# A change to a kernel

A Trainium2 kernel in raw Bass. Each change is traced through the code before it is run; then its result is given, and at the end why.

## The inputs

From the reference program:

~~~python
D_MODEL = 1024
BATCH = 1
SEQ = 512
DEPTH = 2
DEC_BATCH = 8
DEC_SEQ = 16
PAST_LEN = 512
CHUNK = 64
QBLOCK = 128
N_A = DEPTH // 2
N_B = DEPTH - N_A
H_A = 4
DK_A = D_MODEL // 2 // H_A
DV_A = D_MODEL // H_A
KD_A = H_A * DK_A
VD_A = H_A * DV_A
GATE_RANK = 16
GATE_TAU = 16.0
IN_A = 2 * KD_A + 2 * VD_A + GATE_RANK
H_B = 8
NOPE = 128
ROPE = 64
V_B = D_MODEL // H_B
VD_B = H_B * V_B
Q_LORA = 384
KV_LORA = 256
IN_B = Q_LORA + VD_B
ROPE_BASE = 10000.0
EPS = 1e-6
kernel_name = "yoco_gla_mla_streaming_step"
_drawn_inputs = setup_inputs
def setup_inputs(seed: int = 0) -> dict:
    key = jax.random.key(seed)
    ks = jax.random.split(key, 24)
    f32 = jnp.float32
    def w(k, shape, fan_in):
        return jax.random.normal(k, shape, f32) * (fan_in ** -0.5)
    def g(k, shape):
        return 1.0 + 0.05 * jax.random.normal(k, shape, f32)
    return {
        "x_prompt": jax.random.normal(ks[0], (BATCH, SEQ, D_MODEL), f32),
        "x_sample": jax.random.normal(ks[1], (DEC_BATCH, DEC_SEQ, D_MODEL), f32),
        "state_gla": jax.random.normal(ks[2], (N_A, DEC_BATCH, H_A, DK_A, DV_A), f32),
        "cache_ckv": jax.random.normal(ks[3], (DEC_BATCH, PAST_LEN, KV_LORA), f32),
        "cache_krope": jax.random.normal(ks[4], (DEC_BATCH, PAST_LEN, ROPE), f32),
        "a_norm_pre": g(ks[5], (N_A, D_MODEL)),
        "a_w_in": w(ks[6], (N_A, D_MODEL, IN_A), D_MODEL),
        "a_w_gate2": w(ks[7], (N_A, GATE_RANK, KD_A), GATE_RANK),
        "a_b_gate": 0.1 * jax.random.normal(ks[8], (N_A, KD_A), f32),
        "a_head_norm": g(ks[9], (N_A, VD_A)),
        "a_w_out": w(ks[10], (N_A, VD_A, D_MODEL), VD_A),
        "a_norm_post": g(ks[11], (N_A, D_MODEL)),
        "kv_norm": g(ks[12], (D_MODEL,)),
        "kv_w_down": w(ks[13], (D_MODEL, KV_LORA + ROPE), D_MODEL),
        "kv_latent_norm": g(ks[14], (KV_LORA,)),
        "kv_w_uk": w(ks[15], (KV_LORA, H_B * NOPE), KV_LORA),
        "kv_w_uv": w(ks[16], (KV_LORA, VD_B), KV_LORA),
        "b_norm_pre": g(ks[17], (N_B, D_MODEL)),
        "b_w_in": w(ks[18], (N_B, D_MODEL, IN_B), D_MODEL),
        "b_q_norm": g(ks[19], (N_B, Q_LORA)),
        "b_w_uq": w(ks[20], (N_B, Q_LORA, H_B * (NOPE + ROPE)), Q_LORA),
        "b_w_out": w(ks[21], (N_B, VD_B, D_MODEL), VD_B),
        "b_norm_post": g(ks[22], (N_B, D_MODEL)),
    }
def setup_inputs(seed=0):
    import zlib
    import numpy as np
    out = dict(_drawn_inputs(seed))
    spreads = {}
    factors = {}
    for name, (base, spread) in spreads.items():
        noise = np.random.default_rng([zlib.crc32(name.encode()), seed]).standard_normal(out[name].shape)
        drawn = base * np.exp(spread * noise) if base else spread * noise
        out[name] = __import__('jax').numpy.asarray(drawn.astype(out[name].dtype))
    for name, factor in factors.items():
        out[name] = (out[name] * factor).astype(out[name].dtype)
    return out
~~~

## The kernel

This version passes the check below. Parts that the changes do not touch are left out, as marked.

~~~python
import concourse.bass as bass
from concourse import mybir
from contextlib import ExitStack
P = 128
D = 1024
KD = D // P
SEQ = 512
SB, SL = 8, 16
PAST = 512
NP = SEQ // P
NT = NP + 1
TOK = NT * P
HALF = TOK // 2
HA, DK, DV = 4, 128, 256
RANK = 16
HB, NOPE, ROPE, VB = 8, 128, 64, 128
RH = ROPE // 2
QL, KL = 384, 256
KQ, KC = QL // P, KL // P
EPS = 1e-6
NEG = -float(2 ** 120)
SCALE = (NOPE + ROPE) ** -0.5
PIECE = 1024
NSTAGE = 4
NBANK = 4
VG = DV + RANK
EARLY_GATE = 2
def columns(sizes):
    out, at = {}, 0
    for name, n in sizes:
        out[name] = (at, at + n)
        at += n
    return out, at
CONST, NCONST = columns((("ident", P), ("mask_p", P), ("mask_s", P), ("parity", 2), ("cos", NT * RH), ("sin", NT * RH)))
CONST_R, NCONST_R = columns((("cum_p", P + 2), ("cum_s", P + 2), ("early", P), ("late", P), ("ones", P), ("others", 2 * P)))
def slabs():
    def halves(w, base, gain):
        return [[(w, k, k + 4, base, 256, gain)] for k in (0, 4)]
    def nope(h):
        return ("b_w_uq", 0, KQ, h * (NOPE + ROPE), NOPE, "b_q_norm"), ("kv_w_uk", 0, KC, h * NOPE, NOPE, None)
    def head(h):
        return *nope(h), ("w_ukT", h, h + 1, 0, KL, None)
    out = {"v0g": [[("v0g", 2 * j, 2 * j + 2, 0, VG, None)] for j in range(KD // 2)]}
    for h in range(HA):
        qk = [[("a_w_in", 0, KD, h * DK, DK, None)], [("a_w_in", 0, KD, (HA + h) * DK, DK, None)]]
        v, g = (halves("a_w_in", base + h * DV, None) for base in (2 * HA * DK, 2 * HA * DK + HA * DV))
        for name, x in ((("g", h), g), (("qk", h), qk)) if h == 0 else ((("qk", h), qk), (("v", h), v), (("g", h), g)):
            out[name] = x
    for s in range(4):
# ... lines 50 to 66 left out
SLABS = slabs()
SLAB_NO = {name: n for n, name in enumerate(SLABS)}
SLAB_AT = {name: n % 2 for name, n in SLAB_NO.items()}
HALF_AT = {name: 0 for name in SLABS}
SLAB_AT["v0g"] = 3
PITCH = {name: 2 * VG if name == "v0g" else PIECE for name in SLABS}
# ... lines 73 to 78 left out
def halves_of(name):
    return {(SLAB_AT[name], HALF_AT[name] + i) for i in range(1 if name[0] in ("uvn", "hd") else 2)}
def slabs_before():
    held, out = {}, {}
    for name in SLABS:
        out[name] = list(dict.fromkeys(held[at] for at in sorted(halves_of(name)) if at in held))
        held.update((at, name) for at in halves_of(name))
    return out
BEFORE = slabs_before()
def steps():
    out = []
    def load(name):
        out.extend(("piece", name, j) for j in range(len(SLABS[name])))
    for k in range(KD):
        out += [("xk", k)]
        if k % 2 == 0:
            out += [("piece", "v0g", k // 2)]
        out += [("xq", k), ("vx", k)]
        if k == KD - 2:
            out += [("gw",)]
    out += [("rq",), ("gf",), ("gfl",)]
    out += [("vg", i) for i in range(3)]
    load(("g", 0))
    out += [("g0", 0), ("glT",), ("const",), ("g0", 1)]
    for t in range(NT):
        out += [("z", t)]
    load(("qk", 0))
    out += [("ln",), ("g0", 2), ("lg", 0), ("lg", 1), ("lgh", 0), ("qp", 0), ("lg", 2), ("lgh", 1), ("lg", 3), ("lgh", 2), ("kp", 0), ("c", 0),
            ("lg", 4), ("lgh", 3), ("c", 1), ("lgh", 4), ("c", 2), ("c", 3), ("c", 4)]
    out += [("lds", 0), ("g0", 3)]
    for h in range(HA):
        last = h + 1 == HA
        if h:
            out += [("e", h), ("qp", h), ("q", h)]
        else:
            out += [("em",), ("k", h)]
        if h:
            out += [("k", h), ("qlo", h), ("klo", h)]
            load(("g", h))
            out += [("v", h)]
        out += [("kT", h)]
        if h:
            out += [("vs", h)]
        else:
            out += [("e", h), ("q", h), ("qlo", h), ("klo", h)]
        out += [("sc", h)]
        if not h:
            load(("qk", h + 1))
            out += [("sclo", h), ("U", h), ("g0", 4), ("Slo", h), ("stp", h)]
        else:
            out += [("sclo", h), ("U", h), ("Slo", h), ("stp", h)]
            load(("wo", "A", 0) if last else ("qk", h + 1))
            out += [("gl", t) for t in range(EARLY_GATE)] if last else [("gt", h), ("gts", h)]
        out += [("os", h), ("Us", h, 0), ("Us", h, 1), ("sts", h)]
        if last:
            out += [("o", h), ("ldr",)]
            for t in range(EARLY_GATE, NT):
                out += [("gl", t), ("oT", t - EARLY_GATE)]
            out += [("oT", t) for t in range(NT - EARLY_GATE, NT)]
            load(("wo", "A", 1))
        else:
            load(("v", h + 1))
            out += [("o", h), ("lds", h + 1)]
    project_out(out, load, "A")
    latent_layer(out, load)
    project_out(out, load, "B")
    return out
# ... lines 146 to 196 left out
def prompt_heads(out, load):
    for h in range(-1, HB):
# ... lines 199 to 212 left out
        elif h == 4:
            out += [("piece", ("wo", "B", 0), 0)]
        elif h == 5:
            out += [("ct", 0), ("cr", 0)]
        elif h == 6:
            out += [("ct", 1), ("cr", 1), ("ss", 0), ("cs", 0)]
def samples(out, load):
    for b in range(SB):
# ... lines 221 to 229 left out
        if b == 4:
            out += [("piece", ("wo", "B", 0), 1)]
        if b in (5, 6):
            out += [("y0", b - 5), ("piece", "uv", b - 5)]
        if b == SB - 1:
            load(("wo", "B", 1))
# ... lines 236 to 238 left out
PARTS = {
    "const": ("sp", "act"), "piece": ("sp", "pool", "act", "dve"), "lds": ("sp",), "sts": ("sp",), "stp": ("sp",), "ldr": ("sp",),
    "och": ("sp",), "y0": ("pe", "act", "dve"), "oy": ("sp",), "keep": ("sp",), "ldk": ("sp",), "yt": ("pe", "act"), "xk": ("act", "dve"), "xq": ("act", "pool"), "vx": ("pe",), "rq": ("pe", "dve", "pool"), "gw": ("act", "dve"),
    "gf": ("dve", "act"), "gfl": ("dve",), "vg": ("act", "dve"), "glT": ("pe", "act"), "g0": ("pe", "act", "dve"), "kp": ("pe", "act"), "em": ("act",), "xT": ("pe", "act", "dve"),
    "z": ("pe", "dve", "act"), "ln": ("act",), "lg": ("dve",), "lgh": ("act", "dve"), "qp": ("pe",), "rs": ("act",), "c": ("pe", "act"), "e": ("act",),
    "q": ("dve", "act"), "k": ("pe", "dve", "act"), "qlo": ("dve",), "klo": ("dve",),
    "v": ("pe", "act", "dve"), "vs": ("pe", "act", "dve"), "kT": ("pe", "act", "dve"), "sc": ("pe", "dve", "act"),
    "sclo": ("dve",), "gt": ("pe", "act", "dve"), "gts": ("pe", "act", "dve"), "U": ("pe", "dve", "act"),
    "Slo": ("dve",), "os": ("pe", "act", "pool", "dve"), "o": ("pe", "act", "pool", "dve"), "Us": ("pe", "dve"),
    "oT": ("pe", "act", "dve"), "y": ("pe", "act", "dve"), "ys": ("pe", "act", "dve"), "r": ("pool", "dve"),
    "rx": ("pool", "dve"), "lc": ("pe", "act", "dve"), "lcn": ("pool", "dve"), "gl": ("pe", "act", "dve"),
    "cn": ("act", "dve"), "cT": ("pe", "act", "dve"), "qa": ("pe", "act", "dve"), "qas": ("pe", "act", "dve"),
    "kq": ("pe", "act", "dve"), "kqs": ("pe", "act", "dve"), "qs": ("pool", "dve"), "gb": ("pe", "act", "dve"),
    "qT": ("pe", "act", "dve"), "qr": ("pe", "dve"), "qrT": ("pe", "act", "dve"), "qn": ("pe", "act", "dve"),
    "N": ("dve",), "Oh": ("act", "dve"), "cx": ("pe", "act", "dve"), "soh": ("act", "dve"), "kh": ("pe", "act", "dve"), "vh": ("pe", "act", "dve"), "qabs": ("pe", "act", "dve"),
    "S": ("pe", "dve", "act"), "T": ("pe", "act", "dve"), "O": ("pe", "dve"), "ct": ("sp", "act", "dve"),
    "cr": ("sp", "act", "pool"), "ss": ("pe", "dve", "act"), "cs": ("sp", "act", "pool"),
    "st": ("pe", "act", "dve"), "sv": ("pe", "dve"), "so": ("pe", "dve"),
}
def parts(step):
    if step == ("xq", 0):
        return ("act",)
    if step == ("qp", 0):
        return ("pe", "act")
    if step == ("k", 0):
        return ("dve", "act")
    if step[0] == "piece" and not any(w[5] for w in SLABS[step[1]][step[2]]):
        return ("sp", "act", "dve")
    return PARTS[step[0]]
LAST_READER = {k: [e for e in p if e in ("act", "dve")][-1] for k, p in PARTS.items() if "pe" in p and len(p) > 1}
LAST_READER.update({k: "dve" for k in ("k", "sc", "U")})
LAST_READER["S"] = LAST_READER["ss"] = "act"
LAST_READER["z"] = LAST_READER["vg"] = "dve"
STEPS = steps()
assert len(set(STEPS)) == len(STEPS)
STAGED = [s for s in STEPS if s[0] in ("piece", "ct", "cr", "cs")]
STAGED_NO = {s: n for n, s in enumerate(STAGED)}
assert [s[1:] for s in STAGED if s[0] == "piece"] == [(name, j) for name, pieces in SLABS.items() for j in range(len(pieces))]
def stage_counts():
    count, out = [0] * NSTAGE, []
    for n, step in enumerate(STAGED):
        windows = SLABS[step[1]][step[2]] if step[0] == "piece" else [("cache", 0, 1)]
        for w, k0, k1, *_ in windows:
            count[n % NSTAGE] += 16 * (k1 - k0 if w == "uq_rope" else 1)
        out.append(count[n % NSTAGE])
    return out
STAGE_COUNT = stage_counts()
def count_parts():
    at = {e: {} for e in ("pe", "act", "dve", "pool")}
    for s in STEPS:
        for e in at.keys() & set(parts(s)):
            at[e][s] = len(at[e]) + 1
    return at
AT = count_parts()
def read_out(step):
    if step in (("qp", 0), ("kp", 0)):
        return "act", *step
    if step[0] in ("yt", "qp"):
        return "dve", {"yt": "r", "qp": "q"}[step[0]], *step[1:]
    return LAST_READER[step[0]], *step
BANKED = [("vg", i) for i in range(3)] + [s for s in STEPS if "pe" in PARTS[s[0]] and s[0] not in ("vx", "rq") and s != ("k", 0)]
BANK_NO = {s: n for n, s in enumerate(BANKED)}
USERS = {"v0g": ("vx", KD - 1), "kvc": ("lc", NT - 1), "ql0": ("qas",), "kq": ("kqs",), "uqr": ("qr", NT - 1), "uv": ("so",)}
for _h in range(HA):
    USERS["qk", _h] = ("k", _h) if _h else ("kp", 0)
    if _h:
        USERS["v", _h] = ("vs", _h)
    USERS["g", _h] = ("g0", NT - 1) if not _h else ("gts", _h) if _h + 1 < HA else ("gl", NT - 1)
for _ph in "AB":
    for _s in range(4):
        USERS["wo", _ph, _s] = ("ys", _ph, _s) if _s < 3 else ("yt", _ph, NT - 1)
for _s in range(4):
    USERS["gb", _s] = ("gb", _s, 1)
for _h in range(HB):
# ... lines 313 to 315 left out
STAT = {}
# ... lines 317 to 321 left out
NSTAT = max(b for _, b in STAT.values())
UNITS = ((3, 0), (2, 1))
KEY_UNITS = ((0, 3), (1, 2))
def program(nc, dram, outs):
    fp32, fp32r = mybir.dt.float32, mybir.dt.float32r
    ALU, ACT, AX = mybir.AluOpType, mybir.ActivationFunctionType, mybir.AxisListType
    MUL, ADD, SUB = ALU.mult, ALU.add, ALU.subtract
    (y_prompt, y_sample, st_prompt, st_sample, ckv_prompt, krope_prompt, ckv_sample, krope_sample) = outs
    kept = nc.dram_tensor("kept_rows", (P, NT, D), fp32, kind="Internal").ap()
# ... lines 331 to 338 left out
    with ctx:
        def sem(name):
            return ctx.enter_context(nc.semaphore(name))
        place = [-(-nc.sbuf_base // 64) * 64]
        def sb(name, shape, dt=fp32):
            size = 2 if dt == mybir.dt.bfloat16 else 4
            for n in shape[1:]:
                size *= n
            at = place[0]
            place[0] += -(-size // 32) * 32
            assert place[0] <= nc.sbuf_usable_end, (name, place[0], nc.sbuf_usable_end)
            return nc.alloc_sbuf_tensor_at(name, shape, dt, offset=at)
        def pair(name, shape):
            return sb(name + "_hi", shape, fp32r), sb(name + "_lo", shape, fp32r)
        def raw(ap):
            return ap.bitcast(fp32)
        def over(ap, n):
            return ap.unsqueeze(2).to_broadcast([ap.shape[0], ap.shape[1], n])
        def times(ap, n):
            return ap.unsqueeze(1).to_broadcast([ap.shape[0], n, ap.shape[1]])
        stage = [sb(f"stage{i}", [P, PIECE]) for i in range(NSTAGE)]
        slab_at = [place[0] + 8 * PIECE * i for i in range(4)]
        slab = {i: pair(f"slab{i}", [P, 2 * PIECE]) for i in range(2)}
        const = sb("const", [P, NCONST])
        const_r = sb("const_r", [P, NCONST_R], fp32r)
        gain = {n: sb("gain_" + n, [P, k]) for n, k in
# ... lines 365 to 372 left out
        rows_at = place[0]
        rows = sb("rows", [P, NT, D])
        gate_at = place[0]
        gate3 = sb("gate3", [P, HA * DK], fp32r)
# ... lines 377 to 438 left out
        thb = sb("thb", [P, TOK])
        flat_rows = rows[:, :, :].rearrange("p t d -> p (t d)")
        qln = flat_rows[:, 0:NT * QL].rearrange("p (t n) -> p t n", n=QL)
        gateT = flat_rows.rearrange("p (h n) -> p h n", n=TOK)
# ... lines 443 to 472 left out
        def put(at, name, shape, dt=fp32):
            place[0] = at
            return sb(name, shape, dt)
# ... lines 476 to 486 left out
        assert place[0] <= block_at[3]
        place[0] = block_at[4]
        slab[2] = pair("slab2", [P, 2 * PIECE])
        assert place[0] <= phase_at
        pb = [ctx.enter_context(nc.psum_tensor(f"bank{i}", [P, 2, 512], fp32)) for i in range(NBANK)]
        flat = [b[:, :, :].rearrange("p a n -> p (a n)") for b in pb]
        def cst(name, p=P):
            a, b = CONST[name]
            return const[0:p, a:b]
        def cst_r(name, p=P):
            a, b = CONST_R[name]
            return const_r[0:p, a:b]
        ident = cst("ident")
        def rotary_to(t, p):
            return qS[p, :, t * P:(t + 1) * P] if t < NP else qS_s[p, :, :, :].rearrange("p b h n -> p h b n")
        def rotary_from(row, t):
            v = row[0:ROPE, :].rearrange("p (h n) -> p h n", n=P)
            return v if t < NP else v.rearrange("p h (b n) -> p h b n", n=SL)
        def first_raw(kind):
            return rows[:, 4 if kind == "qp" else 3, D - TOK:D]
        def first_gate(t):
            return th0[:, t, :] if t < 3 else th1[:, :] if t < 4 else Em[:, 0:DV]
        def late_gate(t):
            return Em[:, t * DV:(t + 1) * DV] if t < EARLY_GATE else th[:, (t - EARLY_GATE) * DV:(t - EARLY_GATE + 1) * DV]
        def latent_to(i, t):
            return cT[i][:, :, t * P:(t + 1) * P] if t < NP else cT_s[i][:, :, :]
        def values_to(g, i, t):
            return vN[:, 4:HB, i, t, :] if g == 0 else vN[:, 0:4, i, t, :]
        def by_stream(x, h):
            return x.rearrange("p k b (h n) -> p k b h n", n=SL)[:, :, :, h, :]
        def S1(name, src=None, t=None):
            a, b = STAT[name]
            src = stat if src is None else src
            return src[:, a:b] if t is None else src[:, a + t:a + t + 1]
        done = {"pe": sem("tensor_done"), "act": sem("scalar_done"), "dve": sem("vector_done"), "pool": sem("gpsimd_done")}
        act_own, dve_own, pool_own = sem("scalar_own"), sem("vector_own"), sem("gpsimd_own")
        consts_in, const_r_in, x_in, gains_in = sem("consts_in"), sem("const_r_in"), [sem(f"x{k}_in") for k in range(KD)], sem("gains_in")
        first_gain_in = sem("first_gain_in")
# ... lines 525 to 528 left out
        def after(eng, who, *step):
            eng.wait_ge(done[who], AT[who][step])
        def before_bank(eng, step):
            n = BANK_NO[step]
            if n >= NBANK:
                after(eng, *read_out(BANKED[n - NBANK]))
            return pb[n % NBANK], flat[n % NBANK]
        def banks(step):
            n = BANK_NO[step] % NBANK
            return pb[n], flat[n]
        def weights(name):
            at = HALF_AT[name] * PIECE
            return [x[:, at:] for x in slab[SLAB_AT[name]]]
        def value(h):
            return vN[:, (h + 4) % HB, :, :, :]
        def spot(n, i):
            _kind, name, j = STAGED[n]
            _w, k0, k1, _c0, cols, _g = SLABS[name][j][i]
            if name == "kq":
                wide = sum(w[4] for w in SLABS[name][j])
                at = sum(w[4] for w in SLABS[name][j][:i])
                return stage[n % NSTAGE][:, 0:(k1 - k0) * wide].rearrange("p (k n) -> p k n", n=wide)[:, :, at:at + cols]
            at = sum((w[2] - w[1]) * w[4] for w in SLABS[name][j][:i])
            return stage[n % NSTAGE][:, at:at + (k1 - k0) * cols].rearrange("p (k n) -> p k n", n=cols)
        def staged_as(kind, step):
            x = stage[STAGED_NO[step] % NSTAGE]
            if kind == "cr":
                return x[:, 0:PAST]
            return x[:, :].rearrange("p (k n) -> p k n", n=PAST if kind == "ct" else KL)
        def used(name, j):
            return sum((w[2] - w[1]) * w[4] for w in SLABS[name][j])
        block = ctx.enter_context(nc.Block())
        @block.sync
        def _(sp):
            def load_stage(n):
                step = STAGED[n]
                if n >= NSTAGE:
                    old = STAGED[n - NSTAGE]
                    after(sp, parts(old)[-1], *old)
                if step[0] != "piece":
                    b, m = step[1], PAST if step[0] == "cr" else KC * PAST
                    source = {"ct": "ckvT", "cr": "kropeT", "cs": "cache_ckv"}[step[0]]
# ... lines 571 to 588 left out
            def load_x(k):
                sp.dma_start(x_raw[:, k, :], dram["xT"][:, k, :]).then_inc(x_in[k], 16)
# ... lines 591 to 593 left out
            for k in range(1, KD):
                load_x(k)
                if k % 2 == 0:
                    load_stage(k // 2)
            sp.dma_start(const[:, :], dram["const"]).then_inc(consts_in, 16)
            sp.dma_start(gate_raw[:, :], dram["gate3"]).then_inc(gate_in, 16)
            for n, g in gain.items():
                if n != "a_norm_pre":
                    sp.dma_start(g[:, :], dram[n]).then_inc(gains_in, 16)
            for step in STEPS:
# ... lines 604 to 606 left out
                if step in STAGED_NO:
                    n = STAGED_NO[step] + NSTAGE
                    if n < len(STAGED):
                        load_stage(n)
                elif kind == "const":
                    sp.dma_start(const_raw[:, :], dram["const_r"]).then_inc(const_r_in, 16)
                elif kind == "lds":
# ... lines 614 to 622 left out
                elif kind == "sts":
                    h = step[1]
                    after(sp, "dve", "Us", h, 1)
                    sp.dma_start(st_sample[0, :, h].rearrange("b k v -> k b v"), st_s[:, :, :]).then_inc(state_out, 16)
                elif kind == "stp":
                    h = step[1]
                    after(sp, "dve", "U", h)
# ... lines 630 to 664 left out
            def link(ins):
                own[0] += 1
                ins.then_inc(pool_own, 1)
                pool.wait_ge(pool_own, own[0])
            def rms(name, width, count, factor=1.0):
                s, r = S1(name), S1(name, stat2)
                link(pool.tensor_scalar(r, s, 1.0 / width, EPS, MUL, ADD))
                if factor == 1.0:
                    return pool.tensor_tensor(r, r, minus_half[:, 0:count], ALU.pow)
                link(pool.tensor_tensor(r, r, minus_half[:, 0:count], ALU.pow))
                return pool.tensor_scalar(r, r, factor, None, MUL)
# ... lines 676 to 747 left out
        def _(act):
            def copy(out, in_):
                return act.activation(out, in_, ACT.Copy)
            act.wait_ge(first_gain_in, 16)
            for step in STEPS:
# ... lines 753 to 758 left out
                bank, row = banks(step) if step in BANK_NO else (None, None)
                if kind == "const":
                    act.wait_ge(const_r_in, 16)
                    last = copy(const_r[:, :], const_raw[:, :])
                elif kind == "piece":
                    _, name, j = step
                    n = STAGED_NO[step]
# ... lines 766 to 779 left out
                elif kind == "gw":
                    act.wait_ge(gate_in, 16)
                    last = copy(gate3[:, :], gate_raw[:, :])
                elif kind == "gf":
                    act.wait_ge(ones_set, 2)
                    last = copy(gl3[:, :, :].rearrange("p t (g n) -> p t g n", n=32)[:, :, 0:2, 0:RANK],
                                glf[:, :, :].unsqueeze(2).to_broadcast([P, NT, 2, RANK]))
                elif kind == "glT":
                    last = copy(glT3[:, :], row[:, 0:TOK])
                elif kind == "vg":
                    act.wait_ge(done["pool"], AT["pool"][("rq",)])
                    for t in range(2 * step[1], min(2 * step[1] + 2, NT)):
                        last = act.activation(vv[0][:, t, :], bank[:, t % 2, 0:DV], ACT.Copy, scale=S1(("rr",), stat2, t))
                elif kind == "g0":
                    t = step[1]
                    if t > 3:
# ... lines 796 to 807 left out
                    v = bank[:, :, 0:2 * (P + 2)].rearrange("p a (h n) -> p a h n", n=P + 2)
                    copy(cumT[:, :, t * P:(t + 1) * P].rearrange("p (a h) n -> p a h n", a=2), v[:, :, :, 0:P])
                    last = copy(decay[:, :, t:t + 1].rearrange("p (a h) n -> p a h n", a=2), v[:, :, :, P:P + 1])
                elif kind == "e":
                    h = step[1]
                    if h:
                        after(act, "dve", "k", h - 1)
                        after(act, "dve", "Us", h - 1, 1)
                    if h == 1:
                        after(act, "dve", "g0", 4)
                    act.activation(Ep[:, :], cumT[:, h, :], ACT.Exp)
                    if h:
                        act.activation(Em[:, :], cumT[:, h, :], ACT.Exp, scale=-1.0)
                    last = act.activation(eB[:, :], decay[:, h, :], ACT.Exp)
                elif kind == "em":
                    after(act, "dve", "g0", 2)
                    last = act.activation(Em[:, :], cumT[:, 0, :], ACT.Exp, scale=-1.0)
                elif kind in ("qp", "kp"):
                    last = copy(first_raw(kind).rearrange("p (a n) -> p a n", a=2), bank[:, :, 0:HALF])
                elif kind == "q":
                    last = copy(qT[0][:, :], tmp[:, :])
                elif kind == "k":
                    last = copy(kT[0][:, :], kt[:, :])
                elif kind == "sc":
                    last = copy(scT[0][:, :], tmp[:, :])
                elif kind == "v":
                    for t in range(NP):
                        last = act.activation(vv[0][:, t, :], row[:, t * DV:(t + 1) * DV], ACT.Copy, scale=S1(("rr",), stat2, t))
                elif kind == "gl":
                    t = step[1]
                    if t < EARLY_GATE:
                        after(act, "dve", "k", HA - 1)
                    else:
                        after(act, "dve", "Slo", HA - 1)
                        act.wait_ge(final_out, 16 * HA)
                    last = act.activation(late_gate(t), bank[:, 0, 0:DV], ACT.Tanh, scale=S1(("rh",), stat2, t))
                elif kind == "vs":
# ... lines 845 to 847 left out
                elif kind == "gt":
                    h = step[1]
                    if h:
                        after(act, "dve", "Slo", h)
                        act.wait_ge(final_out, 16 * (h + 1))
                    for t in range(NP):
# ... lines 854 to 900 left out
                elif kind == "gb":
                    _, s, j = step
                    after(act, "dve", *(("gb", s, 0) if j else ("gb", s + 1, 1) if s < 3 else ("kqs",)))
                    last = act.activation(thb[:, :].rearrange("p (a n) -> p a n", a=2), bank[:, :, 0:HALF], ACT.Tanh, scale=0.5)
                elif kind == "qrT":
                    t = step[1]
# ... lines 907 to 909 left out
                elif kind == "qn":
                    last = copy(qN[0][:, :].rearrange("p (a n) -> p a n", a=2), bank[:, :, 0:HALF])
                elif kind == "kh":
                    last = copy(kN[0][:, :], bank[:, 0, :])
# ... lines 914 to 969 left out
        def _(dve):
            own = [0]
            def link(ins):
                own[0] += 1
                ins.then_inc(dve_own, 1)
                dve.wait_ge(dve_own, own[0])
            def tt(out, a, b, op):
                return dve.tensor_tensor(out, a, b, op)
            def low(lo, full, hi):
                return dve.tensor_tensor(lo, full, raw(hi), SUB)
            def split_parity():
                for own, v in zip(v_own, vv):
                    ins = tt(own[:, :, :], times(raw(v[:, NP, :]), 2), over(cst("parity"), DV), MUL)
                return ins
            def rotate(out, src, tables, scratch):
                cos, sin = tables
                m = src.shape[1]
                t1, t2 = (scratch[:, i * m * RH:(i + 1) * m * RH].rearrange("p (m n) -> p m n", n=RH) for i in range(2))
                a, b = src[:, :, 0:RH], src[:, :, RH:ROPE]
                tt(t1, a, cos, MUL)
                link(tt(t2, b, sin, MUL))
                link(tt(out[:, :, 0:RH], t1, t2, SUB))
                tt(t1, b, cos, MUL)
                link(tt(t2, a, sin, MUL))
                return tt(out[:, :, RH:ROPE], t1, t2, ADD)
            dve.wait_ge(first_gain_in, 16)
            for step in STEPS:
# ... lines 997 to 1001 left out
                bank, row = banks(step) if step in BANK_NO else (None, None)
                if kind == "piece":
                    _, name, j = step
                    m = used(name, j)
# ... lines 1006 to 1008 left out
                elif kind == "xk":
                    k = step[1]
                    last = dve.scalar_tensor_tensor(hat[1][:, k, :], x_raw[:, k, :], gain["a_norm_pre"][:, k:k + 1], raw(hat[0][:, k, :]), MUL, SUB)
                elif kind == "rq":
                    last = dve.tensor_scalar(S1(("r",), stat2), banks(("vg", 2))[0][:, 1, 0:NT], 1.0 / D, EPS, MUL, ADD)
                elif kind == "gw":
                    last = low(gate3[32:64, :], gate_raw[32:64, :], gate3[32:64, :])
                elif kind == "gf":
                    dve.wait_ge(done["pool"], AT["pool"][("rq",)])
                    after(dve, "pe", "vx", KD - 1)
                    for i in range(3):
                        m = min(2, NT - 2 * i)
                        last = tt(glf[:, 2 * i:2 * i + m, :], banks(("vg", i))[0][:, 0:m, DV:VG], over(S1(("r",), stat2)[:, 2 * i:2 * i + m], RANK), MUL)
                elif kind == "gfl":
                    dve.wait_ge(done["act"], AT["act"][("gf",)])
                    last = low(gl3[:, :, 64:64 + RANK], glf[:, :, :], gl3[:, :, 0:RANK])
                elif kind == "vg":
                    for t in range(2 * step[1], min(2 * step[1] + 2, NT)):
                        last = dve.scalar_tensor_tensor(vv[1][:, t, :], bank[:, t % 2, 0:DV], S1(("rr",), stat2, t), raw(vv[0][:, t, :]), MUL, SUB)
                    if step[1] == 2:
                        dve.wait_ge(consts_in, 16)
                        link(last)
                        last = split_parity()
                elif kind == "g0":
                    t = step[1]
                    last = dve.scalar_tensor_tensor(rows[:, t, 0:DV], first_gate(t), 1.0, bank[:, 0, 0:DV], ADD, MUL)
                elif kind in ("xT", "oT"):
                    t = step[-1]
                    c = slice(t * P, (t + 1) * P)
                    last = low(hat[1][:, :, c], row.rearrange("p (k n) -> p k n", n=P), hat[0][:, :, c])
                elif kind == "z":
                    v = z_min[:, step[1], :]
                    link(dve.tensor_scalar(v, bank[:, 0, :], 0.0, None, ALU.min))
                    last = dve.scalar_tensor_tensor(z_abs[:, step[1], :], v, 2.0, bank[:, 0, :], MUL, SUB)
                elif kind == "lg":
                    after(dve, "act", "ln")
                    t = step[1]
                    last = tt(z_min[:, t, :], z_min[:, t, :], z_abs[:, t, :], SUB)
                elif kind == "lgh":
                    t = step[1]
                    last = low(lg[1][:, t, :], z_min[:, t, :], lg[0][:, t, :])
                elif kind == "q":
                    h = step[1]
                    after(dve, "act", "e", h)
                    if h == 0:
                        after(dve, "act", "const")
                        dve.wait_ge(own_set, 1)
                    if h:
                        after(dve, "pe", "qp", h)
                        v = banks(("qp", h))[0][:, :, 0:HALF]
                    else:
                        after(dve, "act", "qp", 0)
                        v = first_raw("qp").rearrange("p (a n) -> p a n", a=2)
                    link(dve.scalar_tensor_tensor(tmp[:, :].rearrange("p (a n) -> p a n", a=2), v, DK ** -0.5,
                                                  Ep[:, :].rearrange("p (a n) -> p a n", a=2), MUL, MUL))
                    mine = q_own[:, :, :].rearrange("p (g e) n -> p g e n", e=2)
                    q_s = tmp[:, SEQ:TOK].rearrange("p (g e n) -> p g e n", e=2, n=SL)
                    for e in range(2):
                        last = dve.tensor_copy(mine[:, :, e, e * SL:(e + 1) * SL], q_s[:, :, e, :])
                elif kind == "k":
                    if step[1] == 0:
                        after(dve, "act", "em")
                        after(dve, "act", "kp", 0)
                    v = bank[:, :, 0:HALF] if step[1] else first_raw("kp").rearrange("p (a n) -> p a n", a=2)
                    last = tt(kt[:, :].rearrange("p (a n) -> p a n", a=2), v, Em[:, :].rearrange("p (a n) -> p a n", a=2), MUL)
                elif kind == "qlo":
                    after(dve, "act", "q", step[1])
                    last = low(qT[1][:, :], tmp[:, :], qT[0][:, :])
                elif kind == "klo":
                    after(dve, "act", "k", step[1])
                    last = low(kT[1][:, :], kt[:, :], kT[0][:, :])
                elif kind == "sc":
                    tt(tmp[:, 0:SEQ].rearrange("p (t n) -> p t n", n=P), bank[:, 0, :].rearrange("p (t n) -> p t n", n=P),
                       times(cst("mask_p"), NP), MUL)
                    last = tt(tmp[:, SEQ:TOK], bank[:, 1, 0:P], cst("mask_s"), MUL)
                elif kind == "sclo":
                    after(dve, "act", "sc", step[1])
                    last = low(scT[1][:, :], tmp[:, :], scT[0][:, :])
                elif kind == "v":
                    for t in range(NP):
                        last = dve.scalar_tensor_tensor(vv[1][:, t, :], row[:, t * DV:(t + 1) * DV], S1(("rr",), stat2, t), raw(vv[0][:, t, :]), MUL, SUB)
                elif kind == "gl":
                    t = step[1]
                    v = late_gate(t)
                    o = rows[:, t, (HA - 1) * DV:HA * DV]
                    if t < EARLY_GATE:
                        last = dve.scalar_tensor_tensor(o, v, 1.0, bank[:, 0, 0:DV], ADD, MUL)
# ... lines 1096 to 1103 left out
                elif kind == "gt":
                    h = step[1]
                    last = dve.scalar_tensor_tensor(rows[:, 0:NP, h * DV:(h + 1) * DV], th.rearrange("p (t n) -> p t n", n=DV), 1.0,
                                                    row.rearrange("p (t n) -> p t n", n=DV), ADD, MUL)
                elif kind == "gts":
                    h = step[1]
                    last = dve.scalar_tensor_tensor(rows[:, NP, h * DV:(h + 1) * DV], Em[:, 0:DV], 1.0, bank[:, 0, 0:DV], ADD, MUL)
                elif kind == "U":
                    if step[1]:
                        dve.wait_ge(final_out, 16 * step[1])
                    for t in range(NP):
# ... lines 1115 to 1122 left out
                        else:
                            last = dve.tensor_scalar(st_in[:, 0, :], u, e_end, None, MUL)
                elif kind == "Slo":
                    after(dve, "act", "U", step[1])
                    last = low(st[1][:, 1:, :], st_in[:, 1:, :], st[0][:, 1:, :])
# ... lines 1128 to 1135 left out
                elif kind in ("o", "os"):
                    h = step[1]
                    for i, t in enumerate(range(NP) if kind == "o" else [NP]):
                        v = rows[:, t, h * DV:(h + 1) * DV]
                        o = row[:, i * DV:(i + 1) * DV]
                        last = (dve.scalar_tensor_tensor(v, o, S1(("o", h), stat2, t), v, MUL, MUL) if h + 1 < HA or t < EARLY_GATE
# ... lines 1142 to 1146 left out
                elif kind in ("y", "ys"):
                    _, ph, s = step
                    t = slice(0, NP) if kind == "y" else slice(NP, NT)
                    m = NP if kind == "y" else 1
                    y = rows if ph == "A" else y_rows
                    dve.wait_ge(post_in, 32 if ph == "A" else 48)
                    last = tt(y[:, t, s * 256:(s + 1) * 256], row[:, 0:m * 256].rearrange("p (t n) -> p t n", n=256),
                              times(post[:, s * 256:(s + 1) * 256], m), MUL)
                elif kind == "r":
                    _, ph, t = step
                    dve.wait_ge(rest_in, 32 if ph == "A" else 48)
                    r = S1(("yr", ph, t), stat2)
                    y, x = (rows, x1) if ph == "A" else (y_rows, xB)
                    yb, _row = banks(("yt", ph, t))
                    link(dve.scalar_tensor_tensor(y[:, t, 768:D], yb[:, 0, 0:256], r, post[:, 768:D], MUL, MUL))
                    dve.scalar_tensor_tensor(x[:, t, 0:768], y[:, t, 0:768], r, x[:, t, 0:768], MUL, ADD)
                    last = tt(x[:, t, 768:D], y[:, t, 768:D], x[:, t, 768:D], ADD)
                elif kind == "rx":
                    t = step[1]
                    last = dve.tensor_scalar(rows[:, t, :], x1[:, t, :], S1(("x1", t), stat2), None, MUL)
                elif kind == "lc":
                    if step[1] == 0:
# ... lines 1169 to 1272 left out
        def _(pe):
            def mm3(out, a, b, first, last):
                pe.matmul(out, a[0], b[0], start=first, stop=False)
                pe.matmul(out, a[0], b[1], start=False, stop=False)
                return pe.matmul(out, a[1], b[0], start=False, stop=last)
            def cut(pair_, *idx):
                return tuple(x[idx] for x in pair_)
            A_ = slice(None)
            def natural(row, name, tiles, cols, kts, src):
                w = [x[:, :].rearrange("p (j m) -> p j m", m=PIECE)[:, :, 0:4 * cols].rearrange("p j (k n) -> p j k n", n=cols) for x in weights(name)]
                for i, t in enumerate(tiles):
                    if name[0] == "wo" and name[1] == "A":
                        after(pe, "dve", "oT", t)
                    for k in range(kts):
                        if not src and (t, k) == (NP, 0):
                            after(pe, "dve", "soh")
                        last = mm3(row[:, i * 256:i * 256 + cols], cut(src, A_, k, slice(t * P, (t + 1) * P)) if src else outT(k, t),
                                   cut(w, A_, k // 4, k % 4), k == 0, k == kts - 1)
                return last
            def outT(k, t):
                return qS[:, k, t * P:(t + 1) * P] if t < NP else oS_s[:, k, :], oT_lo[:, k, t * P:(t + 1) * P]
            def ready(name):
                after(pe, "dve", "piece", name, len(SLABS[name]) - 1)
            for step in STEPS:
                if "pe" not in parts(step):
# ... lines 1298 to 1300 left out
                if kind in ("xT", "oT"):
# ... lines 1302 to 1306 left out
                    for k in range(KD):
                        last = pe.transpose(row[:, k * P:(k + 1) * P], rows[:, t, k * P:(k + 1) * P], ident)
                elif kind == "vx":
                    k = step[1]
                    after(pe, "dve", "xk", k)
                    after(pe, "dve", "piece", "v0g", k // 2)
                    w = [x[:, k * VG:(k + 1) * VG] for x in weights("v0g")]
                    for t in range(NT):
                        last = mm3(banks(("vg", t // 2))[0][:, t % 2, 0:VG], cut(hat, A_, k, slice(t * P, (t + 1) * P)), w, k == 0, k == KD - 1)
                elif kind == "rq":
                    after(pe, "pool", "xq", KD - 1)
                    for t in range(NT):
                        last = pe.matmul(banks(("vg", 2))[0][:, 1, t:t + 1], xsq[:, 0, t * P:(t + 1) * P], ones1[:, 0:1], start=True, stop=True)
                elif kind == "glT":
                    pe.wait_ge(done["dve"], AT["dve"][("gfl",)])
                    pe.wait_ge(consts_in, 16)
                    for t in range(NT):
                        last = pe.transpose(row[:, t * P:(t + 1) * P], raw(gl3[:, t, :]), ident)
                elif kind == "z":
                    t = step[1]
                    pe.wait_ge(done["act"], AT["act"][("glT",)])
                    pe.wait_ge(done["dve"], AT["dve"][("gw",)])
                    last = pe.matmul(bank[:, 0, :], glT3[:, t * P:(t + 1) * P], gate3[:, :], start=True, stop=True)
                elif kind == "g0":
                    ready(("g", 0))
                    last = natural(row, ("g", 0), [step[1]], DV, KD, hat)
                elif kind == "c":
                    t = step[1]
                    after(pe, "dve", "lgh", t)
                    after(pe, "act", "const")
                    m = cst_r("cum_p" if t < NP else "cum_s")
                    for h in range(HA):
                        o = bank[:, h // 2, (h % 2) * (P + 2):(h % 2 + 1) * (P + 2)]
                        pe.matmul(o, lg[0][:, t, h * DK:(h + 1) * DK], m, start=True, stop=False)
                        last = pe.matmul(o, lg[1][:, t, h * DK:(h + 1) * DK], m, start=False, stop=True)
                elif kind in ("qp", "k", "kp"):
                    h = step[1]
                    after(pe, "dve", "piece", ("qk", h), 0 if kind == "qp" else 1)
                    off = 0 if kind == "qp" else PIECE
                    w = [x[:, off:off + KD * DK].rearrange("p (k n) -> p k n", n=DK) for x in weights(("qk", h))]
                    for a in range(2):
                        for k in range(KD):
                            last = mm3(bank[:, a, 0:HALF], cut(w, A_, k), cut(hat, A_, k, slice(a * HALF, (a + 1) * HALF)), k == 0, k == KD - 1)
                elif kind == "gl":
                    ready(("g", HA - 1))
                    last = natural(row, ("g", HA - 1), [step[1]], DV, KD, hat)
                elif kind in ("v", "vs", "gt", "gts"):
                    name = ("v" if kind[0] == "v" else "g", step[1])
                    ready(name)
                    last = natural(row, name, [NP] if kind[-1] == "s" else range(NP), DV, KD, hat)
                elif kind == "kT":
                    after(pe, "dve", "k", step[1])
                    for t in range(NT):
                        last = pe.transpose(row[:, t * P:(t + 1) * P], kt[:, t * P:(t + 1) * P], ident)
                elif kind == "sc":
                    h = step[1]
                    after(pe, "dve", "klo", h)
                    for t in range(NT):
                        c = slice(t * P, (t + 1) * P)
                        last = mm3(row[:, c], cut(kT, A_, c), cut(qT, A_, c), True, True)
                elif kind == "U":
                    after(pe, "dve", *(("v", step[1]) if step[1] else ("vg", 2)))
                    after(pe, "dve", "kT", step[1])
                    for t in range(NP):
                        last = mm3(row[:, t * DV:(t + 1) * DV], cut(kn, A_, t), cut(vv, A_, t), True, True)
                elif kind == "Us":
                    _, h, j = step
                    after(pe, "dve", *(("vs", h) if h else ("vg", 2)))
                    after(pe, "dve", "kT", h)
                    for n, (x, y) in enumerate(((0, 0), (0, 1), (1, 0))):
                        for g in range(2):
                            own = slice((2 * j + g) * 2 * SL, (2 * j + g + 1) * 2 * SL)
                            last = pe.matmul(bank[:, g, :], kn[x][own, NP, :], v_own[y][own, :, :].rearrange("p e n -> p (e n)"), start=n == 0, stop=n == 2)
                elif kind == "o":
                    h = step[1]
                    after(pe, "dve", "sclo", h)
                    after(pe, "dve", "Slo", h)
                    for t in range(NP):
                        c = slice(t * P, (t + 1) * P)
# ... lines 1386 to 1389 left out
                elif kind == "os":
                    h = step[1]
                    pe.wait_ge(state_in, 16 * (h + 1))
                    for e in range(2):
                        for g in range(SB // 2):
                            b = 2 * g + e
                            pe.matmul(row[g * 2 * SL:(g + 1) * 2 * SL, 0:DV], q_own[:, b, :], st_s[:, b, :], start=e == 0, stop=False)
                    after(pe, "dve", "sclo", h)
                    after(pe, "dve", *(("vs", h) if h else ("vg", 2)))
                    last = mm3(row[:, 0:DV], cut(scT, A_, slice(SEQ, TOK)), cut(vv, A_, NP), False, True)
                elif kind in ("y", "ys"):
# ... lines 1401 to 1433 left out
                elif kind == "gb":
# ... lines 1435 to 1437 left out
                    for a in range(2):
                        for k in range(KD):
                            last = mm3(bank[:, a, 0:HALF], cut(w, A_, k, slice(j * P, (j + 1) * P)), cut(hat, A_, k, slice(a * HALF, (a + 1) * HALF)), k == 0, k == KD - 1)
                elif kind == "qr":
                    t = step[1]
# ... lines 1443 to 1453 left out
                elif kind == "qn":
# ... lines 1455 to 1457 left out
                    for a in range(2):
                        for k in range(KQ):
                            last = mm3(bank[:, a, 0:HALF], cut(w, A_, k), cut(qlT, A_, k, slice(a * HALF, (a + 1) * HALF)), k == 0, k == KQ - 1)
                elif kind == "kh":
                    h = step[1]
# ... lines 1463 to 1545 left out
_INS = ["x_prompt", "x_sample", "state_gla", "cache_ckv", "cache_krope", "a_norm_pre", "a_w_in", "a_w_gate2", "a_b_gate",
        "a_head_norm", "a_w_out", "a_norm_post", "kv_norm", "kv_w_down", "kv_latent_norm", "kv_w_uk", "kv_w_uv",
        "b_norm_pre", "b_w_in", "b_q_norm", "b_w_uq", "b_w_out", "b_norm_post"]
_GAINS = ["a_norm_pre", "a_head_norm", "kv_norm", "b_norm_pre", "b_q_norm"]
_OUTS = [(1, SEQ, D), (SB, SL, D), (1, 1, HA, DK, DV), (1, SB, HA, DK, DV), (1, SEQ, KL), (1, SEQ, ROPE), (SB, SL, KL), (SB, SL, ROPE)]
# ... lines 1551 to 1553 left out
    before = (i[:, None] <= i[None, :]).astype(np.float32)
# ... lines 1555 to 1568 left out
    const = [np.eye(P), before, before * same, (i[:, None] // SL % 2 == np.arange(2)[None, :]), np.cos(ang), np.sin(ang)]
    const_r = [cum_p, cum_s, row * (1 - half.T * 0 - (i >= P // 2)[None, :]), row * np.where(i >= P // 2, NEG, 0.0)[None, :], row * np.ones((1, P)), row * others[None, :]]
    return [np.ascontiguousarray(np.concatenate(x, axis=1).astype(np.float32)) for x in (const, const_r)]
def kernel(**inputs):
# ... lines 1573 to 1578 left out
    data = {name: _np.ascontiguousarray(inputs[name]) for name in _INS}
    data["const"], data["const_r"] = constants()
    for name in _GAINS:
        data[name] = _np.ascontiguousarray(data[name].reshape(-1, P).T)
# ... lines 1583 to 1594 left out
    data["kropeT"] = _np.ascontiguousarray(_np.tile(data["cache_krope"].transpose(0, 2, 1), (1, 2, 1)))
    data["w_ukT"] = _np.ascontiguousarray(data["kv_w_uk"].reshape(KL, HB, NOPE).transpose(2, 1, 0))
    for name, a in data.items():
        arrays[f"in_{name}_dram"] = a
        dram[name] = nc.dram_tensor(f"in_{name}_dram", a.shape, _mybir.dt.from_np(a.dtype), kind="ExternalInput").ap()
    outs = [nc.dram_tensor(f"out_{i}_dram", shape, _mybir.dt.float32, kind="ExternalOutput").ap() for i, shape in enumerate(_OUTS)]
# ... lines 1601 to 1604 left out
~~~

## The check

Each version is built for the chip and then run in the instruction-level simulator with its race detector on. The run must end, and the outputs must be finite and agree with the reference within bounds. A version can fail by a data race, a semaphore race, a deadlock, NaN or inf, wrong values, a read of memory that it has not written, or a refusal by the build. The simulator fills memory that was never written with NaN and refuses most reads of bytes that still belong to an earlier tile.

## Change 1, to the kernel above

~~~diff
--- before.py
+++ after.py
@@ -96,19 +96,19 @@
         out += [("xq", k), ("vx", k)]
         if k == KD - 2:
             out += [("gw",)]
-    out += [("rq",), ("gf",), ("gfl",)]
-    out += [("vg", i) for i in range(3)]
     load(("g", 0))
-    out += [("g0", 0), ("glT",), ("const",), ("g0", 1)]
+    out += [("rq",), ("vg", 0), ("gf",), ("gfl",), ("vg", 1), ("vg", 2), ("g0", 0), ("glT",), ("const",), ("piece", ("qk", 0), 0), ("g0", 1)]
     for t in range(NT):
         out += [("z", t)]
-    load(("qk", 0))
+    out += [("piece", ("qk", 0), 1)]
     out += [("ln",), ("g0", 2), ("lg", 0), ("lg", 1), ("lgh", 0), ("qp", 0), ("lg", 2), ("lgh", 1), ("lg", 3), ("lgh", 2), ("kp", 0), ("c", 0),
             ("lg", 4), ("lgh", 3), ("c", 1), ("lgh", 4), ("c", 2), ("c", 3), ("c", 4)]
     out += [("lds", 0), ("g0", 3)]
     for h in range(HA):
         last = h + 1 == HA
-        if h:
+        if h == 1:
+            out += [("e", h), ("q", h)]
+        elif h:
             out += [("e", h), ("qp", h), ("q", h)]
         else:
             out += [("em",), ("k", h)]
@@ -120,11 +120,11 @@
         if h:
             out += [("vs", h)]
         else:
-            out += [("e", h), ("q", h), ("qlo", h), ("klo", h)]
+            out += [("g0", 4), ("klo", h), ("e", h), ("q", h), ("qlo", h), ("U", h)]
         out += [("sc", h)]
         if not h:
             load(("qk", h + 1))
-            out += [("sclo", h), ("U", h), ("g0", 4), ("Slo", h), ("stp", h)]
+            out += [("Slo", h), ("stp", h), ("sclo", h), ("qp", h + 1)]
         else:
             out += [("sclo", h), ("U", h), ("Slo", h), ("stp", h)]
             load(("wo", "A", 0) if last else ("qk", h + 1))
@@ -258,7 +258,7 @@
 def parts(step):
     if step == ("xq", 0):
         return ("act",)
-    if step == ("qp", 0):
+    if step in (("qp", 0), ("qp", 1)):
         return ("pe", "act")
     if step == ("k", 0):
         return ("dve", "act")
@@ -291,7 +291,7 @@
     return at
 AT = count_parts()
 def read_out(step):
-    if step in (("qp", 0), ("kp", 0)):
+    if step in (("qp", 0), ("qp", 1), ("kp", 0)):
         return "act", *step
     if step[0] in ("yt", "qp"):
         return "dve", {"yt": "r", "qp": "q"}[step[0]], *step[1:]
@@ -502,8 +502,8 @@
         def rotary_from(row, t):
             v = row[0:ROPE, :].rearrange("p (h n) -> p h n", n=P)
             return v if t < NP else v.rearrange("p h (b n) -> p h b n", n=SL)
-        def first_raw(kind):
-            return rows[:, 4 if kind == "qp" else 3, D - TOK:D]
+        def first_raw(kind, h):
+            return rows[:, 4 - h if kind == "qp" else 2, D - TOK:D]
         def first_gate(t):
             return th0[:, t, :] if t < 3 else th1[:, :] if t < 4 else Em[:, 0:DV]
         def late_gate(t):
@@ -823,7 +823,7 @@
                     after(act, "dve", "g0", 2)
                     last = act.activation(Em[:, :], cumT[:, 0, :], ACT.Exp, scale=-1.0)
                 elif kind in ("qp", "kp"):
-                    last = copy(first_raw(kind).rearrange("p (a n) -> p a n", a=2), bank[:, :, 0:HALF])
+                    last = copy(first_raw(kind, step[1]).rearrange("p (a n) -> p a n", a=2), bank[:, :, 0:HALF])
                 elif kind == "q":
                     last = copy(qT[0][:, :], tmp[:, :])
                 elif kind == "k":
@@ -1053,12 +1053,12 @@
                     if h == 0:
                         after(dve, "act", "const")
                         dve.wait_ge(own_set, 1)
-                    if h:
+                    if h > 1:
                         after(dve, "pe", "qp", h)
                         v = banks(("qp", h))[0][:, :, 0:HALF]
                     else:
-                        after(dve, "act", "qp", 0)
-                        v = first_raw("qp").rearrange("p (a n) -> p a n", a=2)
+                        after(dve, "act", "qp", h)
+                        v = first_raw("qp", h).rearrange("p (a n) -> p a n", a=2)
                     link(dve.scalar_tensor_tensor(tmp[:, :].rearrange("p (a n) -> p a n", a=2), v, DK ** -0.5,
                                                   Ep[:, :].rearrange("p (a n) -> p a n", a=2), MUL, MUL))
                     mine = q_own[:, :, :].rearrange("p (g e) n -> p g e n", e=2)
@@ -1069,7 +1069,7 @@
                     if step[1] == 0:
                         after(dve, "act", "em")
                         after(dve, "act", "kp", 0)
-                    v = bank[:, :, 0:HALF] if step[1] else first_raw("kp").rearrange("p (a n) -> p a n", a=2)
+                    v = bank[:, :, 0:HALF] if step[1] else first_raw("kp", 0).rearrange("p (a n) -> p a n", a=2)
                     last = tt(kt[:, :].rearrange("p (a n) -> p a n", a=2), v, Em[:, :].rearrange("p (a n) -> p a n", a=2), MUL)
                 elif kind == "qlo":
                     after(dve, "act", "q", step[1])
@@ -1361,6 +1361,7 @@
                 elif kind == "sc":
                     h = step[1]
                     after(pe, "dve", "klo", h)
+                    after(pe, "dve", "qlo", h)
                     for t in range(NT):
                         c = slice(t * P, (t + 1) * P)
                         last = mm3(row[:, c], cut(kT, A_, c), cut(qT, A_, c), True, True)
~~~

### Trace

1. The diff by hunks.
- `steps()`, start: the ("g",0) pieces move ahead of `rq`. `vg` 0 moves ahead of `gf`, and `vg` 1, 2 come after `gfl`. Piece (qk0,0) moves ahead of `g0` 1 and the z steps, while (qk0,1) stays after them.
- `steps()`, heads: head 0 becomes kT, g0 4, klo, e, q, qlo, U, sc, pieces of qk1, Slo, stp, sclo, qp 1, os. Head 1 loses its own qp.
- `parts`, `read_out`: qp 1 gains an ACT part, and ACT is its bank reader.
- `first_raw(kind, h)`: qp 0 uses row 4, qp 1 row 3, kp row 2, columns 384..1023.
- ACT `qp/kp`, DVE `q` and DVE `k` use the new signature. DVE `q` for h = 1 reads `rows`.
- PE `sc` gains a wait on `qlo`.

2. Staging order. The assert needs pieces in SLABS order: v0g, g0, qk0, qk1, v1. The new list gives v0g 0..3, g0 0..1, qk0 0..1, qk1, v1. Each step occurs once: qp 1 is added in head 0 and the h == 1 branch omits it. Both asserts hold.

3. Bank numbers. BANKED becomes vg 0..2 = 0..2, g0 0 = 3, glT = 4, g0 1 = 5, z = 6..10, g0 2 = 11, qp 0 = 12, kp 0 = 13, c = 14..18, g0 3 = 19, kT 0 = 20, g0 4 = 21, U 0 = 22, sc 0 = 23, qp 1 = 24, os 0 = 25, Us = 26, 27, o 0 = 28, k 1 = 29. Waits at n-4: g0 4 on c 3, U 0 on c 4, sc 0 on g0 3, qp 1 on kT 0, os 0 on g0 4, Us 0 0 on U 0, Us 0 1 on sc 0, o 0 on ACT qp 1, k 1 on os 0. Every target is earlier in STEPS, and every engine walks STEPS in order, so these waits form no cycle.

4. Does `glT` overwrite bank 0 while `gf` still reads it? `read_out(("vg",0))` is DVE vg 0, which now precedes `gf`, and `gf` reads `banks(("vg", 0))` columns DV:VG. The bank wait alone is too early. The glT branch itself waits for `AT["dve"][("gfl",)]` before its transposes, and `gfl` waits for ACT `gf`, which follows DVE `gf`. That line closes it. Banks 1 and 2 are released by DVE vg 1 and vg 2, both after `gf`.

5. Can ACT and DVE read one PSUM bank together? The Trainium skill's PSUM page counts read against read as a collision. ACT runs vg 0, gf, vg 1, vg 2. DVE vg 0 uses `vv[0]`, which ACT vg 0 writes. The per-step wait is in lines 997-1001, left out, but the unchanged branch has no other source for that order. DVE `gf` then touches all three vg slots. ACT has entered `gf`, whose source `glf` DVE writes, so ACT vg 1 starts only after DVE `gf`. After that, DVE vg i follows ACT vg i while ACT has moved to another slot. No overlap results.

6. Is `rr` ready for DVE vg 0, now ahead of the printed pool wait in `gf`? ACT vg 0 has `act.wait_ge(done["pool"], AT["pool"][("rq",)])`, and DVE vg 0 follows ACT vg 0. Pool rq needs DVE rq, which needs PE rq, behind the last vx in PE order. Both statistics and accumulated values are complete.

7. ("g",0) pieces ahead of rq. They write slab 1 (slab number 1, 1 % 2 = 1), while v0g sits in slab 3. PE rq reads `xsq`. The placements of `xsq`, `x_raw` and `const_raw` are left out, as are the piece waits. The SP `const` transfer also loses an indirect order: it stands behind `load_stage`, which waits for DVE pieces, and those no longer follow vg. Whether a buffer overlaps cannot be settled from the printed lines; this stays a residual risk. The same holds for piece (qk0,0) ahead of z: its writes go to half 0 of slab 0, and piece 1 remains after z.

8. Head 0, `Em`. ACT `em` writes it, DVE k 0 reads it, and g0 4 reuses `Em[:, 0:DV]`. DVE k 0 still precedes g0 4; the ACT wait for t > 3 is in left-out lines and is untouched. ACT e 1 rewrites Em after `after(act, "dve", "g0", 4)`, still printed.

9. Head 0, `klo` before `qlo`. Formerly PE sc waiting for klo implied qlo. Now klo is earlier, so klo alone would leave `qT[1]` unwritten. The added `after(pe, "dve", "qlo", h)` covers it, and `qlo` waits for ACT q, covering `qT[0]`. `tmp` goes q 0, ACT q, qlo, sc 0, ACT sc, sclo, q 1: each overwrite follows its last reader.

10. U 0 before sc 0. PE U needs vg 2 and kT 0, both earlier. DVE U follows DVE q 0, which waited for ACT e 0, so `eB` is written. Slo waits for ACT U. The `stp` transfer waits for DVE U. ACT U waits on nothing later in STEPS in the printed lines.

11. qp 1. PE waits for piece (qk1,0); slab 1 previously held g0, whose user g0 4 is now PE step 21, before the load. v 1 takes slab 0, last used by kp 0. ACT copies the bank to `rows[:, 3, 384:1024]`; rows 2, 3, 4 are disjoint, and g0 writes only columns 0:256. Head 0's `o` and `os` also touch only 0:256. DVE q 1 reads row 3 after `after(dve, "act", "qp", h)`. DVE gt 1, which writes columns 256:512, is later on the same engine.

12. The removed wait. Old DVE q 1 waited for PE qp 1, which stood after PE os 0 and o 0. PE qp 1 now stands before them, so does q 1 overwrite `q_own` or `qT` while os 0 or o 0 reads? DVE os 0 and o 0 consume the PE rows of those steps and stand before q 1 on DVE. So PE has finished both before `q_own` changes. ACT q 1 copies `tmp` only after DVE q 1, so `qT[0]` is equally safe. `Ep` is rewritten by ACT e 1 after Us 0 1 on DVE, which is after q 0.

13. Operands: the new copy is ACT from PSUM fp32 to SBUF fp32, 2 × 320 columns, and DVE q 1 takes both tensors from SBUF. Both are legal.

14. Weighing. No printed line yields a fault. The riskiest new access is `gf` reading slot 0 after vg 0 released it, closed by the `gfl` wait in `glT`; next is `q_own` in q 1, closed by DVE os/o order. Overlays of the slab areas in left-out lines are the remaining doubt, and could show as a data race or a refused read. The forecast is a pass.

Verdict before the run: it passes the check (chance of passing: 73 in 100).

### Result

The version passed the check. It also gave the right result on a Trainium2 chip.

## Why change 1 passed

A near version read memory that it had not written, or went out of bounds:

~~~text
RuntimeError: Attempt to read data for sbuf tensor qT_hi_85 (id: 42) accessed memory that's potentially conflicting with
  - z_abs_105 (line 350, 
~~~

From that version to this one:

~~~diff
--- before.py
+++ after.py
@@ -1362,4 +1362,5 @@
                     h = step[1]
                     after(pe, "dve", "klo", h)
+                    after(pe, "dve", "qlo", h)
                     for t in range(NT):
                         c = slice(t * P, (t + 1) * P)
~~~

Head 0 is where it could most easily have broken. Before the change the order was `("e", h), ("q", h), ("qlo", h), ("klo", h)`, so PE `sc`, waiting only for `klo`, was also covered for `qlo`, which came ahead of `klo` on DVE. Now `("klo", h)` comes ahead of `e`, `q` and `qlo`. A wait for `klo` then says nothing about `qT`, whose high half ACT `q` writes and whose low half DVE `qlo` writes. PE's other printed waits up to `sc` 0 do not cover it either: `U` waits for `vg` 2 and `kT`, and the bank of `sc` was released by `g0` 3.

The added `after(pe, "dve", "qlo", h)` restores the order. DVE `qlo` itself waits with `after(dve, "act", "q", step[1])`, so one wait covers both halves.

The near version lacks exactly this line. Its message says that a read of `qT_hi` met bytes potentially conflicting with `z_abs`, an earlier buffer at that place. The message does not name the reader, but the only line that differs stands in PE's `sc` branch, and it adds an order only for head 0, since the other heads keep `qlo` ahead of `klo`. The reader is therefore the matmul of `sc` 0, running before ACT `q` 0 had written. In the kernel before the change the order of `qlo` before `klo` gave this protection. The deciding rule, that a wait covers only what precedes its target, comes from the code; the refusal comes from the message.

The trace in hindsight. The forecast was right. Step 9 decided it: it saw that `klo` no longer implies `qlo` and that the added wait covers both halves of `qT`.

One step is false. Step 11 calls `g0` 4 "now PE step 21"; 21 is its bank number, and its PE count is 28: 8 `vx`, `rq`, `g0` 0, `glT`, `g0` 1, 5 `z`, `g0` 2, `qp` 0, `kp` 0, 5 `c`, `g0` 3, `kT` 0, `g0` 4.

Step 14 ranks the `gf` bank read as riskiest, while the near run points to the wait of step 9. Steps 5, 7, 8, 10 and 12 rest partly on left-out lines. The result settles the doubt of step 7 about overlays for this order: the simulator's checks found no fault, and the chip run gave the right result.

To carry over. When steps on one engine are reordered, check each consumer that waits for only the last of several producers, here `sc` on `klo`, and see that every operand it reads still has a wait behind its writer.
